# A change to a kernel

A Trainium2 kernel in raw Bass. Each change is traced through the code before it is run; then its result is given, and at the end why.

## The inputs

From the reference program:

~~~python
D_MODEL = 1024
BATCH = 1
SEQ = 256
DEPTH = 2
LRU_WIDTH = 512
LRU_BLOCKS = 8
LRU_BLOCK = LRU_WIDTH // LRU_BLOCKS
LRU_C = 8.0
CONV_WIDTH = 4
RWKV_HEADS = 8
RWKV_HEAD = 64
RWKV_WIDTH = RWKV_HEADS * RWKV_HEAD
W_LORA = 64
A_LORA = 64
G_LORA = 128
LN_X_EPS = 1e-5 * RWKV_HEAD
MLSTM_HEADS = 8
MLSTM_HEAD = 128
MLSTM_WIDTH = MLSTM_HEADS * MLSTM_HEAD
MLSTM_CHUNK = 128
D_FF = 2816
N_EXPERTS = 8
TOP_K = 2
EXPERT_BLOCK = 256
RMS_EPS = 1e-6
EVEN_IN = 2 * LRU_WIDTH + 3 * RWKV_WIDTH + W_LORA + A_LORA + G_LORA
ODD_IN = 2 * MLSTM_WIDTH + 2 * MLSTM_HEADS
kernel_name = 'hybrid_rglru_rwkv7_mlstm_moe'
~~~

The reference program's inputs, by name, type and shape:

~~~text
x: float32 [1, 256, 1024]
l0_norm_mix: float32 [1024]
l0_w_in: float32 [1024, 2816]
l0_conv_w: float32 [4, 512]
l0_conv_b: float32 [512]
l0_gate_a_w: float32 [8, 64, 64]
l0_gate_a_b: float32 [512]
l0_gate_x_w: float32 [8, 64, 64]
l0_gate_x_b: float32 [512]
l0_lru_lambda: float32 [512]
l0_shift_mu: float32 [1792]
l0_w0: float32 [512]
l0_w_up: float32 [64, 512]
l0_a0: float32 [512]
l0_a_up: float32 [64, 512]
l0_g_up: float32 [128, 512]
l0_k_k: float32 [512]
l0_k_a: float32 [512]
l0_r_k: float32 [8, 64]
l0_ln_x_w: float32 [512]
l0_ln_x_b: float32 [512]
l0_w_out: float32 [1024, 1024]
l0_norm_ffn: float32 [1024]
l0_ffn_w1: float32 [1024, 2816]
l0_ffn_w3: float32 [1024, 2816]
l0_ffn_w2: float32 [2816, 1024]
l1_norm_mix: float32 [1024]
l1_w_in: float32 [1024, 2064]
l1_conv_w: float32 [4, 1024]
l1_conv_b: float32 [1024]
l1_wq: float32 [8, 128, 128]
l1_wk: float32 [8, 128, 128]
l1_wv: float32 [8, 128, 128]
l1_ig_b: float32 [8]
l1_fg_b: float32 [8]
l1_mh_norm_w: float32 [1024]
l1_w_out: float32 [1024, 1024]
l1_norm_ffn: float32 [1024]
l1_router: float32 [1024, 8]
l1_moe_w1: float32 [8, 1024, 2816]
l1_moe_w3: float32 [8, 1024, 2816]
l1_moe_w2: float32 [8, 2816, 1024]
final_norm: float32 [1024]
~~~

## The kernel

This version passes the check below. Parts that the changes do not touch are left out, as marked.

~~~python
from contextlib import ExitStack
import numpy as np
import concourse.bass as bass
from concourse import mybir
ALU = mybir.AluOpType
ACT = mybir.ActivationFunctionType
AX = mybir.AxisListType
F32 = mybir.dt.float32
I32 = mybir.dt.int32
U32 = mybir.dt.uint32
U8 = mybir.dt.uint8
P = 128
T = 256
D = 1024
KD = D // P
CH = T // P
# ... lines 17 to 21 left out
NPROD = 7
P1, P6, P5, P7, P4, P2, P3 = range(1, NPROD + 1)
E = 8
HD = 64
# ... lines 26 to 29 left out
SLOTS = 96
# ... lines 31 to 34 left out
STAGES = 2 * E
UNITS = STAGES * KD
PAIRED = E * NB
USLOTS = 10
# ... lines 39 to 42 left out
SMALL = (1, 4, 7)
SMALL_CAP = 64
ORDER = [7] + [SMALL.index(p) if p in SMALL else len(SMALL) + [q for q in range(1, E) if q not in SMALL].index(p) for p in range(1, E)]
# ... lines 46 to 52 left out
    VECS[_name] = NV
    NV += _n
# ... lines 55 to 65 stand in the diff
    c[:, IDENT:IDENT + P] = s == t
    c[:, BLK:BLK + P] = s // HD == t // HD
    c[:, ONES:ONES + P] = 1.0
    c[:, MEAN_D:MEAN_D + P] = 1.0 / D
    c[:, BLKM:BLKM + P] = (s // HD == t // HD) / HD
    c[:, SU:SU + P] = s < t
    c[:, FLOOR:FLOOR + P] = np.where(s <= t, 0.0, 1000.0)
    c[:, IOTA:IOTA + P] = t
# ... lines 74 to 77 left out
    c[:, SHORT:SHORT + E] = [32.0 * (p in SMALL) for p in range(E)]
    c[:, CAPS:CAPS + E] = [SMALL_CAP if p in SMALL else SLOTS for p in range(E)]
    c[:, MEANS + 8] = 1.0 / D
# ... lines 81 to 90 stand in the diff
    c[:, MASKS:MASKS + L] = s < t
    c[:, MASKS + L:MASKS + 2 * L] = s <= t
# ... lines 93 to 100 left out
def hybrid_rglru_rwkv7_mlstm_moe(nc, A, out):
    ctx = ExitStack()
    with ctx:
        def sb(name, shape, dt=F32):
            return ctx.enter_context(nc.sbuf_tensor(name, shape, dt))
        def sem(name):
            return ctx.enter_context(nc.semaphore(name))
        REG = RS * D
        W = sb("W", [P, 3 * REG + D])
# ... lines 110 to 114 left out
        S = sb("S", [P, SLOT9 + 8 * QN])
        cf = sb("cf", [P, NCONST])
        lm = sb("lm", [P, 2 * L], U8)
        vec = sb("vec", [P, NV])
        misc = sb("misc", [P, 96])
        rs = W[:, RC + RS * D:RC + RS * D + T]
        ps = ctx.enter_context(nc.psum_tensor("ps", [P, 8, 512], F32))
        def view(buf, start, pattern, /, **dims):
            n = 1
            for v in dims.values():
                n *= v
            return buf[:, start:start + n].rearrange(pattern, **dims)
        def col(name, j):
            return vec[:, VECS[name] + j:VECS[name] + j + 1]
        def con(at, rows=slice(0, P), n=P):
            return cf[rows, at:at + n]
        WIN_BLOCKS = [(20, 2), (12, 2), (14, 2), (8, 4), (0, 4), (16, 4), (4, 4)]
        win = []
        at = RA
# ... lines 134 to 142 left out
        at = 0
# ... lines 144 to 216 left out
        at = 0
# ... lines 218 to 231 left out
        row = S[0:8, at0:at0 + 10 * T].rearrange("p (n t) -> p n t", n=10)
# ... lines 233 to 236 left out
        at = 0
# ... lines 238 to 243 left out
        SG = view(S, take(E * T), "p (e t) -> p e t", e=E, t=T)
        OH = view(S, take(CH * E * SLOTS), "p (c e s) -> p c e s", c=CH, e=E, s=SLOTS)
        xtok = xn[:, :, :].rearrange("p (c k) t -> p c (k t)", c=CH)
        xsc = x[:, :, :].rearrange("p (c k) t -> p c (k t)", c=CH)
        xback = view(S, SLOT9, "p (c n) -> p c n", c=CH, n=D)
        rowsel = S[:, at - CH * E * SLOTS:at - CH * E * SLOTS + E * SLOTS].rearrange("p (b s) -> p b s", s=32)
        xmv = SG[:, :, :].rearrange("p (c e) t -> p c (e t)", c=CH)
        landed, turned = SG[:, 0:3, :].rearrange("p e t -> p (e t)"), SG[:, 3:6, :].rearrange("p e t -> p (e t)")
        UN = 2 * 4 * QN
        assert at <= PAIR6 + 2 * D <= PAIR4
        slots = [W[:, UN * i:UN * (i + 1)] for i in range(9)] + [S[:, SLOT9:SLOT9 + UN]]
        w13 = [slot.rearrange("p (w q n) -> p w q n", w=2, q=4, n=QN) for slot in slots]
        xg_over = view(W, UN * OVER_SLOTS, "p (e k s) -> p e k s", e=E, k=KD, s=SLOTS)
# ... lines 257 to 260 left out
        ye = W[:, at1:at1 + D]
        rt = W[:, at1 + D:at1 + D + 128].rearrange("p (n e) -> p n e", n=16)
        wrt = view(W, at1 + D - KD * 32, "p (k e) -> p k e", k=KD, e=32)
        parts = dmat[:, 0, 0:T]
# ... lines 265 to 276 stand in the diff
        gidx = sb("gidx", [P, 24], U32)
        chosen_expert = sb("chosen_expert", [1, E], I32)
        srt = hidT[:, :, :, :].rearrange("p b t n -> p (b t n)")
        old4, new4 = [srt[:, i:i + 32].rearrange("p (a e) -> p a e", a=4) for i in (0, 32)]
        key, rank, place = [srt[:, i:i + 8] for i in (64, 72, 80)]
# ... lines 282 to 291 stand in the diff
        in_wo0 = sem("in_wo0")
        in_u = [sem(f"in_u{i}") for i in range(9)] + [in_late]
        in_f13, in_f2 = in_u[0:3], in_u[3:7]
        U_BASE, D_BASE = [4, 4, 3, 1, 1, 1, 1, 0, 0, 3], 1
        in_xm, in_z, in_qkv, in_wo1, in_rt, in_wrt = sem("in_xm"), sem("in_z"), sem("in_qkv"), sem("in_wo1"), sem("in_rt"), sem("in_wrt")
        stored = sem("stored")
# ... lines 298 to 304 stand in the diff
        omm_done, lora_act, kk_sq, kk_sum, kk_root, kk_ready = [sem(n) for n in
            ("omm_done", "lora_act", "kk_sq", "kk_sum", "kk_root", "kk_ready")]
        z_done, sg_done, am_done, a_done, g_done, g_out, cum_done, e_done = [sem(n) for n in
            ("z_done", "sg_done", "am_done", "a_done", "g_done", "g_out", "cum_done", "e_done")]
        lam_exp, sp4_done, lgelu = sem("lam_exp"), sem("sp4_done"), sem("lgelu")
        conv0, lgate, lgate_out, lth, lroot, y_lru = [sem(n) for n in
            ("conv0", "lgate", "lgate_out", "lth", "lroot", "y_lru")]
        ops_done, tr_done, tr_out, pair_done, pair_out, xt_init, m_raw, low_done, scaled = [sem(n) for n in
            ("ops_done", "tr_done", "tr_out", "pair_done", "pair_out", "xt_init", "m_raw", "low_done", "scaled")]
        bonus_out = sem("bonus_out")
        zmm, zcp, xmm, xcp = sem("zmm"), sem("zcp"), sem("xmm"), sem("xcp")
        nv_done, nv_out, u_done, u_out, st_done, st_out, y_done, y_out = [sem(n) for n in
            ("nv_done", "nv_out", "u_done", "u_out", "st_done", "st_out", "y_done", "y_out")]
        ln_mm, ln_c, ln_sq, ln_root, bonus_mm, y_rw = [sem(n) for n in
            ("ln_mm", "ln_c", "ln_sq", "ln_root", "bonus_mm", "y_rw")]
        wo_done, res_done = sem("wo_done"), sem("res_done")
# ... lines 321 to 323 left out
        up_done, silu_done, hid_done, prod = [sem(n) for n in ("up_done", "silu_done", "hid_done", "prod")]
        xw_done, raw_out, tw_done = sem("xw_done"), sem("raw_out"), sem("tw_done")
# ... lines 326 to 332 left out
        gt_done, p1, rows_in, row_m, rows_done, gtr_done, gtok_out = [sem(n) for n in
            ("gt_done", "p1", "rows_in", "row_m", "rows_done", "gtr_done", "gtok_out")]
        xm_out, z_out, conv1, xc_done, qkv_done, qk_out, kv_out = [sem(n) for n in
            ("xm_out", "z_out", "conv1", "xc_done", "qkv_done", "qk_out", "kv_out")]
        kq_done, dlog_done, exp_done, sT_done, nd_done, nd_out = [sem(n) for n in
            ("kq_done", "dlog_done", "exp_done", "sT_done", "nd_done", "nd_out")]
        rden_done, rms_done, yt_done, ytr_done, y1_done = [sem(n) for n in
            ("rden_done", "rms_done", "yt_done", "ytr_done", "y1_done")]
        wrt_done, parts_out, ms_out = sem("wrt_done"), sem("parts_out"), sem("ms_out")
        lg_done, tk_done, tk_out, rt_exp_in, rt_exp, sel_done, pos_done, count_out, slots_done, flag_done = [sem(n) for n in
            ("lg_done", "tk_done", "tk_out", "rt_exp_in", "rt_exp", "sel_done", "pos_done", "count_out", "slots_done", "flag_done")]
        count_done = sem("count_done")
# ... lines 345 to 351 stand in the diff
        in_wf, WF0 = in_wo0, 16
# ... lines 353 to 359 stand in the diff
            s = unit_slot(n, u)
            before = U_BASE[s]
            for m in range(n):
                before += len([v for v in range(UNITS) if unit_slot(m, v) == s])
            return 16 * (before + u // (OVER_SLOTS if n else USLOTS) + 1)
        def pair_slot(n, v):
            return v % (OVER_PAIRS if n else DSLOTS)
        def pair_in(n, v):
            s = pair_slot(n, v)
            before = D_BASE
            for m in range(n):
# ... lines 371 to 377 stand in the diff
            return 0 if n == 0 else 4 * n - 3
        def tiles(n, g):
            return (0, 2) if n == 0 and g // 2 in SMALL else (0, 1, 2)
        def hids(n, g):
            return sum(len(tiles(m, i)) for m in range(n) for i in range(STAGES)) + sum(len(tiles(n, i)) for i in range(g))
        def yts(n):
# ... lines 384 to 391 stand in the diff
            if g in (0, STAGES - 1):
                return ()
# ... lines 394 to 400 stand in the diff
        block = ctx.enter_context(nc.Block())
        TURNS = [("project", i) for i in range(10)] + [("gate", i) for i in range(4)] + [("project", 10)]
# ... lines 403 to 408 left out
        def half(i):
            return slice(HD * i, HD * i + HD)
        def prods(q, i):
            return NPROD * (q - 1) + i
# ... lines 413 to 416 left out
        def _(sp):
# ... lines 418 to 422 left out
            for b, (j0, n) in enumerate(WIN_BLOCKS):
                if b:
                    sp.dma_start(win[b], w[:, :, j0 * P:(j0 + n) * P]).then_inc(in_win[b], 16)
                if b == 1:
                    sp.dma_start(cf[:, ONES:], A["cf"][:, ONES:]).then_inc(in_late, 16)
# ... lines 428 to 439 left out
            for p in range(3, NPAIR):
                if p == 3:
                    sp.wait_ge(up_done, 2)
                else:
                    sp.wait_ge(prod, prods(p - 3, NPROD))
                load13(p)
            sp.wait_ge(prod, prods(8, NPROD))
            load2(1)
            sp.wait_ge(prod, prods(9, NPROD))
            load2(2)
# ... lines 450 to 456 stand in the diff
            sp.wait_ge(prod, prods(NPAIR + 2, NPROD))
            sp.dma_start(wqkv, A["wqkv"].rearrange("p (a h n) -> p a h n", a=3, h=8)).then_inc(in_qkv, 16)
            sp.wait_ge(prod, prods(NPAIR + 3, NPROD))
# ... lines 460 to 475 left out
            def load_u(n, u):
                p, i = divmod(u, 2 * KD)
                src = chosen_rows(u13, p, i, 2 * KD) if p else u13[u]
                sp.dma_start(w13[unit_slot(n, u)], src.rearrange("p (w q n) -> p w q n", w=2, q=4)).then_inc(in_u[unit_slot(n, u)], 16)
# ... lines 480 to 483 left out
            def refill_unit(n, u):
                ahead = OVER_SLOTS if n else USLOTS
                if u + ahead < UNITS:
                    sp.wait_ge(m_u, UNITS * n + u + 1)
# ... lines 488 to 496 left out
            def first_refills():
                for g in range(STAGES):
                    for k in range(KD):
                        refill_unit(0, g * KD + k)
                        if g * KD + k == KD + 2:
                            sp.wait_ge(ix_done, IX0 + 1)
# ... lines 503 to 508 left out
                sp.wait_ge(m_u, LAST + 1)
# ... lines 510 to 547 left out
            with sp.If(over != 0):
                sp.wait_ge(in_wf, WF0 + 16)
                for n in range(1, PASSES):
                    read_experts()
                    sp.wait_ge(m_u, UNITS * n)
                    for i in range(OVER_SLOTS):
                        load_u(n, i)
                    sp.wait_ge(m_d, NB * E * n)
                    for v in range(OVER_PAIRS):
# ... lines 557 to 565 stand in the diff
            for c, i in ((0, 0), (0, 1), (1, 0), (1, 1)):
                sp.wait_ge(xn_done, 3 * KD + 4 + 2 * c + i + 1)
                sp.dma_start(out[c * P:(c + 1) * P, 512 * i:512 * (i + 1)], xtok[:, c, 512 * i:512 * (i + 1)]).then_inc(stored, 16)
# ... lines 569 to 579 stand in the diff
            nc.gpsimd.tensor_copy(XX[:, :, :, :, :].rearrange("p q x j t -> p (q x j) t"),
                                  con(EYE, n=L).unsqueeze(1).broadcast_to([P, 32, L])).then_inc(xt_init, 1)
# ... lines 582 to 585 left out
                                        DSC.rearrange("p j c -> p (j c)").unsqueeze(2).broadcast_to([P, 4 * NC, L]), ALU.mult).then_inc(scaled, 1)
            pool.wait_ge(m_raw, 2)
# ... lines 588 to 600 stand in the diff
            def gather(e):
                if e > 1:
                    pool.wait_ge(xg_done, XG0 + e - 1)
# ... lines 604 to 631 stand in the diff
                return nc.tensor.matmul(o, l, r, start=start, stop=stop, **kw)
            def summed_mean(i, bank, squares):
# ... lines 634 to 636 left out
            def drained(turn):
                kind, i = TURNS[turn]
                if kind == "gate":
                    pe.wait_ge(lgate_out, i + 1)
                elif i in SHIFTED:
# ... lines 642 to 665 left out
            def pair(i):
                c2, kind = divmod(i, 3)
# ... lines 668 to 857 left out
            for i in range(2):
                pe.wait_ge(y_rw, i + 1)
# ... lines 860 to 868 left out
            def product(q, r, first, weights, moving):
# ... lines 870 to 874 left out
                ins.then_inc(prod, 1)
# ... lines 876 to 905 left out
            def down_pair(d):
# ... lines 907 to 916 left out
                ins.then_inc(prod, 1)
# ... lines 918 to 1075 left out
            def gather(n, i):
                e0, e1 = GATHERS[i]
                pe.wait_ge(oh_done, 2 * n + (1 if i == 0 else 2))
                if n:
                    pe.wait_ge(xs_done, XS0 + 2 * CH)
                o, w = (e1 - e0) * SLOTS, KD * n * len(GATHERS)
                for k in range(KD):
                    if i == 0:
                        bank, at = k // 2, (k % 2) * o
                    else:
                        bank, at = 6 + k % 2, 0
                        if k >= 2:
                            pe.wait_ge(m_xg, xgs(n) + 4 + 8 * (i - 1) + k - 1)
                        elif i == 2:
                            pe.wait_ge(m_xg, xgs(n) + 12)
                        else:
                            pe.wait_ge(sg_out, sgs(n) + 3 + k)
                    for c in range(CH):
                        rows = xsc[:, c, :].rearrange("p (m k) -> p k m", k=KD)[:, k, :] if i else xsc[:, c, k * P:(k + 1) * P]
                        ins = mm(ps[:, bank, at:at + o], rows,
                                 OH[:, c, e0:e1, :].rearrange("p e s -> p (e s)"), c == 0, c == 1)
                    if i or k % 2:
                        ins.then_inc(m_gather, 1)
            def slot_rows():
                pe.wait_ge(oh_done, 2)
                for bank, b0, b1 in ((6, 0, 512), (7, 512, E * SLOTS)):
                    for c in range(CH):
                        ins = mm(ps[:, bank, 0:b1 - b0], con(ONES), OH[:, c, :, :].rearrange("p e s -> p (e s)")[:, b0:b1], c == 0, c == 1)
                ins.then_inc(rr_done, 1)
            def scatter_matrices(n):
# ... lines 1106 to 1111 left out
                for i in range(4):
                    if i >= 2:
                        pe.wait_ge(sg_out, sgs(n) + i - 1)
                    for u in range(2):
                        for c in range(CH):
# ... lines 1117 to 1122 stand in the diff
                        pe.wait_ge(m_yout, E)
                    for i in range(2):
                        h = half(i)
                        mm(ps[:, 2 * c + i, :], SG[h, E - 2, c * P:(c + 1) * P], ye[h, 0:512], True, True).then_inc(m_sc, 1)
                    return
                if e == E - 1:
                    pe.wait_ge(m_add, adds(n, e))
                elif c == 0:
                    pe.wait_ge(m_yout, yts(n) + e + 1)
                pe.wait_ge(m_hid, hids(n, min(2 * e + 3, STAGES - 1)) + 1 + c)
                for i in range(2):
                    if e == E - 1 and c == 0:
                        pe.wait_ge(m_yout, yts(n) + e + i + 1)
                        pe.wait_ge(y_half, YH0 + 2 * n + i - 1)
                    ins = mm(ps[:, 2 * c + i, :], SG[:, e, c * P:(c + 1) * P], ye[:, 512 * i:512 * (i + 1)], True, True)
                    if i or e == E - 1:
                        ins.then_inc(m_sc, 1)
            def up(n, g):
                e = g // 2
                if g >= 4 and g % 2 == 0 and n:
                    pe.wait_ge(m_add, adds(n, e - 1))
# ... lines 1144 to 1150 left out
                for k in range(KD):
                    u = g * KD + k
                    pe.wait_ge(in_u[unit_slot(n, u)], unit_in(n, u))
# ... lines 1154 to 1156 left out
                    for t in tiles(n, g):
                        if k == 0 and (n or g):
                            pe.wait_ge(m_hid, hids(*before) + (tiles(*before).index(t) + 1 if t in tiles(*before) else 0))
                        for w in range(2):
                            for q in range(4):
                                ins = mm(ps[32 * q:32 * q + 32, 2 * t + w, 0:QN], rows[:, k, 32 * t:32 * t + 32],
                                         w13[unit_slot(n, u)][:, w, q, :], k == 0, k == KD - 1)
# ... lines 1164 to 1169 stand in the diff
                if p == 0:
# ... lines 1171 to 1176 stand in the diff
                if p == 5:
                    pe.wait_ge(m_ht, hids(n, 2 * e + 2))
# ... lines 1179 to 1181 left out
                for turn in range(2 if n == 0 and e in SMALL else 3):
                    if turn == 2 and n == 0 and e < E - 1:
                        for u in range(2):
                            h, b = divmod(2 * p + u, NB)
                            for g in range(4):
                                ins = mm(ps[32 * g:32 * g + 32, 7, 0:T], hidT[:, h, 1, 32 * b:32 * b + 32], w2p[:, u, T * g:T * (g + 1)],
                                         p == 0 and u == 0, p == NB - 1 and u == 1, skip_group_check=True)
                        continue
                    for g in range(4):
                        i, odd = divmod(g, 2)
                        u, t = (odd, 1) if turn == 2 else (turn, 2 * odd)
                        h, b = divmod(2 * p + u, NB)
                        ins = mm(ps[32 * g:32 * g + 32, 6 + turn // 2, :], hidT[:, h, t, 32 * b:32 * b + 32],
                                 w2p[:, u, 512 * i:512 * (i + 1)], p == 0 and turn != 1, p == NB - 1 and turn != 0,
                                 skip_group_check=True)
# ... lines 1197 to 1235 left out
            with pe.If(over != 0):
                for n in range(1, PASSES):
                    pe.wait_ge(m_add, adds(n, 0))
                    experts(n)
        @block.scalar
        def _(act):
            n = [0]
            def step(ins):
                n[0] += 1
                ins.then_inc(act_seq, 1)
                act.wait_ge(act_seq, n[0])
            A_ = nc.scalar.activation
            act.dma_start(vec[:, :], A["vecs"]).then_inc(in_con, 16)
            act.dma_start(cf[:, 0:ONES], A["cf"][:, 0:ONES]).then_inc(in_con, 16)
# ... lines 1250 to 1274 left out
            A_(mix[0:HD, 12, :], mix[0:HD, 12, :], ACT.Tanh).then_inc(lora_act, 1)
# ... lines 1276 to 1348 left out
            for c in range(NC):
                c2, u = divmod(c, 2)
                act.wait_ge(nv_done, c + 1)
                A_(RHS[half(u), c2, 0].rearrange("p j v -> p (j v)"), ps[half(u), 0, c2 * T:(c2 + 1) * T], ACT.Copy).then_inc(nv_out, 1)
                act.wait_ge(u_done, 2 * c + 1)
                A_(U[half(u), c2, 0].rearrange("p j v -> p (j v)"), ps[half(u), 2, c2 * T:(c2 + 1) * T], ACT.Copy).then_inc(u_out, 1)
# ... lines 1355 to 1367 left out
            for p in range(1, NPAIR):
                act.wait_ge(prod, prods(p, P1))
                A_(u1, ps[:, region(p, 0), 0:T], ACT.Copy).then_inc(u1_out, 1)
                act.wait_ge(prod, prods(p, P2))
# ... lines 1372 to 1375 left out
            for d in range(ND):
                act.wait_ge(prod, prods(NPAIR + d, P1))
# ... lines 1378 to 1428 left out
            def tokens_out(i):
                for c in range(CH):
                    act.wait_ge(tk_done, 2 * i + c + 1)
                    A_(xtok[:, c, 512 * i:512 * (i + 1)], ps[:, 4 + 2 * i + c, :], ACT.Copy).then_inc(tk_out, 1)
# ... lines 1433 to 1458 left out
                    A_(sil[:, i % 2, :], ps[:, 2 * t, 0:QN], ACT.Silu).then_inc(m_silu, 1)
            def expert_out(n, e):
# ... lines 1461 to 1467 stand in the diff
                        A_(ye[:, 0:512], ps[:, 6, :], ACT.Copy)
                        A_(ye[:, 512:768], ps[:, 7, 0:T], ACT.Copy).then_inc(m_yout, 1)
                    return
                act.wait_ge(m_sc, adds(n, e))
                for i in range(2):
                    for b2 in range(1 if e == E - 1 else 2):
                        ins = A_(ye[64 * b2:64 * b2 + 64, 512 * i:512 * (i + 1)], ps[64 * i:64 * i + 64, 6 + b2, :], ACT.Copy)
                    if i or e == E - 1:
                        ins.then_inc(m_yout, 1)
# ... lines 1477 to 1502 left out
            with act.If(over != 0):
                for turn in range(1, PASSES):
                    expert_out(turn - 1, E - 1)
                    if turn == 1:
                        act.wait_ge(in_xr, XR0 + 32)
# ... lines 1508 to 1512 left out
                act.wait_ge(m_sc, adds(PASSES, 0))
            A_(misc[:, 86:87], con(EPS, n=1), ACT.Sqrt)
            expert_out(0, E - 1)
            for c, i in ((0, 0), (0, 1), (1, 0), (1, 1)):
                act.wait_ge(xn_done, 3 * KD + 2 * c + i + 1)
                A_(junk[:, 2 * c + i, :], xtok[:, c, 512 * i:512 * (i + 1)], ACT.Square, accum_out=fsum[:, 2 * c + i:2 * c + i + 1]).then_inc(sq_done, 1)
# ... lines 1519 to 1522 left out
        def _(dve):
            V = nc.vector
            n = {}
            def step(ins, s=dve_seq):
                n[s.name] = n.get(s.name, 0) + 1
                ins.then_inc(s, 1)
                dve.wait_ge(s, n[s.name])
# ... lines 1530 to 1580 left out
            V.tensor_scalar(misc[:, 24:28], SP4, -2.0, None, ALU.mult).then_inc(sp4_done, 1)
# ... lines 1582 to 1625 left out
            def pair(i):
                c2, kind = divmod(i, 3)
# ... lines 1628 to 1689 left out
            for c in range(NC):
                c2, u = divmod(c, 2)
                dve.wait_ge(nv_done, c + 1)
                V.tensor_copy(RHS[half(u), c2, 1].rearrange("p j v -> p (j v)"), ps[half(u), 1, c2 * T:(c2 + 1) * T]).then_inc(nv_out, 1)
# ... lines 1694 to 1696 left out
                V.tensor_copy(U[half(u), c2, 1].rearrange("p j v -> p (j v)"), ps[half(u), 3, c2 * T:(c2 + 1) * T]).then_inc(u_out, 1)
# ... lines 1698 to 1712 left out
            for i in range(2):
# ... lines 1714 to 1720 left out
                V.tensor_tensor(xn[:, 4 + 2 * i:6 + 2 * i, :], y1f[:, j0, :], gate_rw[:, j0, :], ALU.mult).then_inc(y_rw, 1)
# ... lines 1722 to 1789 left out
            for p in range(1, NPAIR):
# ... lines 1791 to 1794 left out
                dve.wait_ge(prod, prods(p, P6))
# ... lines 1796 to 1798 left out
                dve.wait_ge(prod, prods(p, P7))
# ... lines 1800 to 1805 left out
                dve.wait_ge(prod, prods(p, P4))
                V.tensor_tensor(both[2], pair_of(u3), pair_of(r[3]), ALU.add)
                dve.wait_ge(prod, prods(p, P3))
# ... lines 1809 to 1818 left out
            for d in range(ND):
# ... lines 1820 to 1827 left out
                dve.wait_ge(prod, prods(q, P6))
# ... lines 1829 to 1834 left out
                dve.wait_ge(prod, prods(q, P7))
# ... lines 1836 to 1842 left out
                dve.wait_ge(prod, prods(q, P4))
# ... lines 1844 to 1846 left out
                dve.wait_ge(prod, prods(q, P2))
                V.tensor_tensor(x11, x11, r[0], ALU.add).then_inc(res_done, 1)
                scaled_tile(2 * d)
                dve.wait_ge(prod, prods(q, P3))
# ... lines 1851 to 1948 left out
            iota8 = cf[:, IOTA:IOTA + 8]
# ... lines 1950 to 1968 left out
            def gather_matrices(es, scaled):
                for e in es:
                    for c in range(CH):
                        if scaled:
                            ins = V.tensor_scalar(OH[:, c, e, :], con(IOTA, n=SLOTS), rt[:, 14 + c, e:e + 1], rt[:, 6, 4 + c:5 + c], ALU.is_equal, ALU.mult)
                        else:
                            ins = V.tensor_scalar(OH[:, c, e, :], con(IOTA, n=SLOTS), rt[:, 14 + c, e:e + 1], None, ALU.is_equal)
                ins.then_inc(oh_done, 1)
# ... lines 1977 to 1983 stand in the diff
                    for c in range(CH):
                        ins = V.tensor_scalar(OHg[:, e, c, :], con(order), rt[:, 14 + c, e:e + 1], rt[:, 8 + c, e:e + 1], ALU.is_equal, ALU.mult)
# ... lines 1986 to 1990 left out
            V.tensor_copy(old4[:, 3, :], iota8)
            dve.wait_ge(count_done, 1)
            step(V.tensor_copy(old4[:, 2, :], ps[:, 4, 0:8]), count_out)
            step(V.scalar_tensor_tensor(key, old4[:, 2, :], float(E), con(FIRST_KEY, n=E), ALU.mult, ALU.add))
            step(V.tensor_tensor(less, across(key), key.unsqueeze(2).broadcast_to([P, E, E]), ALU.is_lt))
            step(V.reduce_sum(rank, less, AX.X))
            step(V.tensor_tensor(perm, across(rank), con(RANKS, n=E).unsqueeze(2).broadcast_to([P, E, E]), ALU.is_equal))
# ... lines 1998 to 2006 left out
            step(V.tensor_scalar(rt[:, 6, 3:4], rt[:, 6, 2:3], 0.0, None, ALU.is_gt))
            V.tensor_copy(flag[0:1, 0:1], rt[0:1, 6, 3:4]).then_inc(flag_done, 1)
            step(V.tensor_scalar(old4[:, 0:2, :], new4[:, 0:2, :], 31.5, None, ALU.is_gt))
            step(V.tensor_tensor(old4[:, 0:2, :], old4[:, 0:2, :], con(SHORT, n=E).unsqueeze(1).broadcast_to([P, CH, E]), ALU.mult))
            step(V.tensor_tensor(rt[:, 14:16, :], new4[:, 0:2, :], old4[:, 0:2, :], ALU.add))
            for c in range(CH):
                for k in range(2):
                    ins = V.tensor_scalar(chosen[:, c, k, :], iota8, rt[:, 4 + c, k:k + 1], None, ALU.is_equal)
# ... lines 2015 to 2026 stand in the diff
            step(V.tensor_scalar(rt[:, 7, 0:2], rt[:, 6, 0:2], 1.0, None, ALU.add))
            step(V.reciprocal(rt[:, 7, 0:2], rt[:, 7, 0:2]))
            step(V.tensor_tensor(rt[:, 7, 2:4], rt[:, 7, 0:2], rt[:, 6, 0:2], ALU.mult))
            for c in range(CH):
                V.tensor_scalar(rt[:, 8 + c, :], iota8, rt[:, 4 + c, 0:1], rt[:, 7, c:c + 1], ALU.is_equal, ALU.mult)
                ins = V.tensor_scalar(rt[:, 10 + c, :], iota8, rt[:, 4 + c, 1:2], rt[:, 7, 2 + c:3 + c], ALU.is_equal, ALU.mult)
# ... lines 2033 to 2038 left out
            def slots():
                dve.wait_ge(rr_done, RR0 + 1)
                V.tensor_tensor(rowsel[:, 0:16, :], ps[:, 6, :].rearrange("p (b s) -> p b s", s=32),
                                con(PICK, n=32).unsqueeze(1).broadcast_to([P, 16, 32]), ALU.mult)
# ... lines 2043 to 2071 stand in the diff
                                          vec[:, w0:w0 + KD].unsqueeze(2).broadcast_to([P, KD, 32]), ALU.mult)
                ins.then_inc(xg_done, 1)
            def add(n, e, c):
                dve.wait_ge(m_sc, adds(n, e) + c + 1)
                V.tensor_tensor(xtok[:, c, :], xtok[:, c, :], ps[:, 2 * c:2 * c + 2, :].rearrange("p b n -> p (b n)"), ALU.add).then_inc(m_add, 1)
            def add_half(first, c, i, done):
                dve.wait_ge(m_sc, first + 2 * c + i + 1)
                return V.tensor_tensor(xtok[:, c, 512 * i:512 * (i + 1)], xtok[:, c, 512 * i:512 * (i + 1)], ps[:, 2 * c + i, :], ALU.add).then_inc(done, 1)
            def last_out(n):
                dve.wait_ge(m_d, NB * E * (n + 1))
                for i in range(2):
                    V.tensor_copy(ye[64:128, 512 * i:512 * (i + 1)], ps[64 * i:64 * i + 64, 7, :]).then_inc(y_half, 1)
# ... lines 2084 to 2098 left out
            def experts(n):
                hidden(n, 0)
                if n == 0:
                    slots()
                if n == 0:
                    gathered(1)
                hidden(n, 1)
                if n == 0:
# ... lines 2107 to 2125 stand in the diff
                for c, i in ((0, 0), (0, 1), (1, 0), (1, 1)):
                    add_half(adds(n, E - 1), c, i, m_add)
                dve.wait_ge(m_add, adds(n + 1, 0))
# ... lines 2129 to 2131 left out
            with dve.If(over != 0):
                dve.wait_ge(xs_done, XS0 + CH)
                for turn in range(1, PASSES):
                    added(turn - 1)
                    V.tensor_scalar(rt[:, 14:16, :], rt[:, 14:16, :], -float(SLOTS), None, ALU.add).then_inc(pos_shifted, 1)
# ... lines 2137 to 2141 left out
                dve.wait_ge(m_sc, adds(PASSES, 0))
                dve.wait_ge(in_wf, WF0 + 32)
            def scaled(c, i):
                o = slice(512 * i, 512 * (i + 1))
                V.scalar_tensor_tensor(xtok[:, c, o], xtok[:, c, o], frec[:, c:c + 1], wrow[:, o], ALU.mult, ALU.mult).then_inc(xn_done, 1)
# ... lines 2147 to 2170 left out
    for name, at in VECS.items():
# ... lines 2172 to 2220 left out
~~~

## The check

Each version is built for the chip and then run in the instruction-level simulator with its race detector on. The run must end, and the outputs must be finite and agree with the reference within bounds. A version can fail by a data race, a semaphore race, a deadlock, NaN or inf, wrong values, a read of memory that it has not written, or a refusal by the build. The simulator fills memory that was never written with NaN and refuses most reads of bytes that still belong to an earlier tile.

## Change 1, to the kernel above

~~~diff
--- before.py
+++ after.py
@@ -55,11 +55,10 @@
 EPS, MEAN_D, ONES, BLK, IDENT, BLKM, SU, FLOOR, IOTA, ROWS = [2 * (i > 0) + P * (i - (i > 0)) for i in range(10)]
 MASKS, LOW, EYE = ROWS + P, ROWS + 2 * P, ROWS + 2 * P + (LV - 1) * L
 MEANS, PICK = EYE + L, EYE + L + 32
-TOK, QUARTER, SIDE, EVEN, ODD, SPARE6, SPARE7 = [PICK + 32 + i for i in (0, 2, 3, 4, 5, 6, 7)]
+TOK, QUARTER, EVEN, ODD = [PICK + 32 + i for i in (0, 2, 4, 5)]
 RANKS, FIRST_KEY, SHORT, CAPS = [PICK + 40 + E * i for i in range(4)]
 ROWS_LAST = PICK + 40 + 4 * E
 NCONST = ROWS_LAST + P
-YROWS = 2 * T + 1
 def constants():
     s, t = np.arange(P)[:, None], np.arange(P)[None, :]
     c = np.zeros((P, NCONST), np.float32)
@@ -81,10 +80,8 @@
     c[:, PICK:PICK + 32] = s % 32 == np.arange(32)[None, :]
     p = np.arange(P)
     c[:, TOK], c[:, TOK + 1] = p + 1, p + 1 + P
-    c[:, QUARTER], c[:, SIDE] = p // 32, p // 64
+    c[:, QUARTER] = p // 32 - 4
     c[:, EVEN], c[:, ODD] = (p // 32) % 2 == 0, (p // 32) % 2 == 1
-    c[:, SPARE6] = 8 * T
-    c[:, SPARE7] = 16 * T
     c[:, EPS] = 1e-6
     c[:, EPS + 1] = 1e-5 * HD
     s, t = s % L, np.arange(L)[None, :]
@@ -265,12 +262,12 @@
         assert at1 + D + 128 <= 3 * REG + D
         LAST = UNITS - KD
         wrow = slots[LAST % USLOTS][:, 0:D]
-        yback = [slots[(LAST - 2 + a) % USLOTS][:, D * c:D * (c + 1)] for a in range(2) for c in range(CH)]
+        slot_sel = [cf[:, MASKS:MASKS + T], cf[:, MASKS + T:MASKS + 2 * T], ye[:, 768:768 + T]]
+        token_of = (rt[:, 0:2, :], rt[:, 12:14, :], rt[:, 10:12, :])
         fsum, ftot, frec = misc[:, 88:92], misc[:, 92:94], misc[:, 94:96]
         junk = hidT[:, :, :, :].rearrange("p b t n -> p (b t n)")[:, 0:2048].rearrange("p (c n) -> p c n", c=4)
         vrow, tok4 = misc[:, 0:24], misc[:, 24:48]
-        v6, t6, t7 = misc[:, 48:56], misc[:, 56:64], misc[:, 64:72]
-        zero = S[:, 11584:11584 + D]
+        v6 = misc[:, 48:56]
         gb = sb("gb", [8, 2])
         idx = sb("idx", [P, CH, 8], U32)
         flag = sb("flag", [1, 1], I32)
@@ -282,10 +279,8 @@
         less, perm = [srt[:, i:i + 64].rearrange("p (a e) -> p a e", a=8) for i in (96, 160)]
         moved = srt[:, 256:512].rearrange("p (a b e) -> p a b e", a=4, b=8)
         chosen = srt[:, 512:544].rearrange("p (c k e) -> p c k e", c=CH, k=2)
-        sidx = idx
-        y_rows = nc.dram_tensor("y_rows", (YROWS, D), F32, kind="Internal").ap()
         m_rows = nc.dram_tensor("m_rows", (8, T), F32, kind="Internal").ap()
-        x_rows = nc.dram_tensor("x_rows", (T + 1, D), F32, kind="Internal").ap()
+        x_rows = nc.dram_tensor("x_rows", (T, D), F32, kind="Internal").ap()
         in_x, in_con, in_late = sem("in_x"), sem("in_con"), sem("in_late")
         in_d = [sem(f"in_d{i}") for i in range(7)] + [in_x]
         in_win = in_d[0:7]
@@ -298,7 +293,7 @@
         in_x2, in_win2, in_small0 = in_xm, in_z, in_wo1
         in_m, IM0 = in_con, 32
         in_xr, XR0 = in_xm, 32
-        dve_seq, act_seq, pool_seq = sem("dve_seq"), sem("act_seq"), sem("pool_seq")
+        dve_seq, act_seq = sem("dve_seq"), sem("act_seq")
         sq_done, mean_done, root_done, xn_done = sem("sq_done"), sem("mean_done"), sem("root_done"), sem("xn_done")
         zeroed, sum_done = sem("zeroed"), sem("sum_done")
         proj, part, mixed, lgact = sem("proj"), sem("part"), sem("mixed"), sem("lgact")
@@ -345,7 +340,7 @@
         oh_done, ohg_done, sgt_done, sg_out = [sem(n) for n in ("oh_done", "ohg_done", "sgt_done", "sg_out")]
         m_u, m_silu, m_hid, m_ht, m_d, m_yout, m_sc, m_add, m_gather, m_xg = [sem(n) for n in
             ("m_u", "m_silu", "m_hid", "m_ht", "m_d", "m_yout", "m_sc", "m_add", "m_gather", "m_xg")]
-        pool_io, g_in, y_sent = sem("pool_io"), sem("g_in"), sem("y_sent")
+        pool_io, g_in, sel_made = sem("pool_io"), sem("g_in"), sem("sel_made")
         pos_shifted, PS0 = flag_done, 1
         xs_done, XS0 = lam_exp, 1
         y_half, YH0 = xt_init, 1
@@ -353,7 +348,7 @@
         rr_done, RR0 = z_done, 1
         ix_done, IX0 = sp4_done, 1
         xg_done, XG0 = omm_done, 3
-        ADDS = 4
+        ADDS = 4 * E
         def unit_slot(n, u):
             return u % (OVER_SLOTS if n else USLOTS)
         def unit_in(n, u):
@@ -371,7 +366,7 @@
                 before += len([i for i in range(PAIRED) if pair_slot(m, i) == s])
             return 16 * (before + v // (OVER_PAIRS if n else DSLOTS) + 1)
         def adds(n, e):
-            return 0 if n == 0 else ADDS + (2 * E + 2) * (n - 1) + 2 * e
+            return 4 * e if n == 0 else ADDS + (2 * E + 2) * (n - 1) + 2 * e
         def xgs(n):
             return 0 if n == 0 else 20 * n - 16
         def sgs(n):
@@ -384,8 +379,6 @@
             return 0 if n == 0 else (E + 1) * n - 1
         def gins(e):
             return sum(16 * len(tiles(0, 2 * i)) for i in range(1, e + 1))
-        def sents(e):
-            return sum(16 if i in SMALL else 32 for i in range(e))
         SQ = {"mix0": 0, "ffn0": 1, "mix1": 2, "ffn1": 3, "final": 4}
         def pairs_behind(g, k):
             e, turns = (g - 1) // 2, {}
@@ -394,7 +387,7 @@
             if g == 1:
                 turns = {3: (0,), 5: (1,), 6: (2,), 7: (3, 4)}
             elif g % 2:
-                turns = {1: (0,), 3: (1,), 5: (2,), 7: (3, 4)}
+                turns = {2: (0,), 4: (1,), 5: (2,), 7: (3, 4)}
             else:
                 turns = {1: (5,), 2: (6,), 4: (7,), 5: (8,), 7: (9, 10)}
             return [(e, p) for p in turns.get(k, ())]
@@ -450,7 +443,6 @@
             w = A["l1_w_in"].rearrange("(k p) n -> p k n", p=P)
             sp.wait_ge(prod, prods(NPAIR, NPROD))
             sp.dma_start(wxm, w[:, :, 0:D]).then_inc(in_xm, 16)
-            sp.wait_ge(pool_io, 16 * 5)
             sp.dma_start(wgt, A["wgt"].rearrange("p (k n) -> p k n", k=KD)).then_inc(in_rt, 16)
             sp.wait_ge(prod, prods(NPAIR + 1, NPROD))
             load2(3)
@@ -557,9 +549,9 @@
                         load_d(n, v)
                     if n == 1:
                         sp.wait_ge(m_add, adds(1, 0))
-                        sp.wait_ge(pool_io, 16 * 11)
+                        sp.wait_ge(pool_io, 16 * CH)
                         for c in range(CH):
-                            sp.dma_start(xback[:, c, :], x_rows[1 + P * c:1 + P * (c + 1), :]).then_inc(in_xr, 16)
+                            sp.dma_start(xback[:, c, :], x_rows[P * c:P * (c + 1), :]).then_inc(in_xr, 16)
                     refills(n)
                 sp.wait_ge(m_u, UNITS * PASSES)
                 sp.dma_start(wrow, A["wf"].broadcast_to([P, D])).then_inc(in_wf, 16)
@@ -569,11 +561,6 @@
             sp.wait_ge(stored, 16 * 4)
         @block.gpsimd
         def _(pool):
-            n = [0]
-            def step(ins):
-                n[0] += 1
-                ins.then_inc(pool_seq, 1)
-                pool.wait_ge(pool_seq, n[0])
             nc.gpsimd.memset(lxp[:, :, 0:3], 0.0).then_inc(zeroed, 1)
             pool.wait_ge(in_late, 48)
             pool.wait_ge(proj, 1)
@@ -588,13 +575,6 @@
             for lv in range(2, LV):
                 nc.gpsimd.tensor_tensor(ML[:, lv - 1].rearrange("p q j t -> p (q j) t"), M[:, :, :, :].rearrange("p q j t -> p (q j) t"),
                                         con(LOW + (lv - 1) * L, n=L).unsqueeze(1).broadcast_to([P, 16, L]), ALU.mult).then_inc(low_done, 1)
-            pool.wait_ge(y_rw, 2)
-            pool.wait_ge(prod, prods(2, NPROD))
-            step(nc.gpsimd.memset(zero, 0.0))
-            pool.dma_start(x_rows[0:1, :], zero[0:1, :]).then_inc(pool_io, 16)
-            for i in range(2 * CH):
-                pool.dma_start(y_rows[1 + P * i:1 + P * (i + 1), :], zero).then_inc(pool_io, 16)
-            pool.wait_ge(pool_io, 16 * 5)
             pool.wait_ge(res_done, 16)
             nc.gpsimd.memset(xmp[:, :, 0:3], 0.0).then_inc(zeroed, 1)
             nc.gpsimd.memset(vx[:, :, :, P:P + 1], 1.0).then_inc(zeroed, 1)
@@ -604,28 +584,13 @@
                 for b in tiles(0, 2 * e):
                     nc.gpsimd.indirect_dma_start(landed[:, T * b:T * (b + 1)], None, x_rows.rearrange("r (i n) -> (r i) n", i=4),
                                                  bass.IndirectOffsetOnAxis(ap=gidx[:, 3 * e + b:3 * e + b + 1], axis=0),
-                                                 bounds_check=4 * (T + 1) - 1, oob_is_err=False).then_inc(g_in, 16)
+                                                 bounds_check=4 * T - 1, oob_is_err=False).then_inc(g_in, 16)
             pool.wait_ge(xs_done, XS0 + CH)
             for c in range(CH):
-                pool.dma_start(x_rows[1 + P * c:1 + P * (c + 1), :], xmv[:, c, :]).then_inc(pool_io, 16)
-            pool.wait_ge(pool_io, 16 * 7)
+                pool.dma_start(x_rows[P * c:P * (c + 1), :], xmv[:, c, :]).then_inc(pool_io, 16)
             pool.wait_ge(ix_done, IX0 + 1)
-            for e in range(1, 3):
+            for e in range(1, E):
                 gather(e)
-            for e in range(E - 1):
-                pool.wait_ge(m_yout, e + 1)
-                nc.gpsimd.indirect_dma_start(y_rows.rearrange("r (h n) -> (r h) n", h=2), bass.IndirectOffsetOnAxis(ap=sidx[:, 0, e:e + 1], axis=0),
-                                             ye[:, 0:512], None, bounds_check=2 * YROWS - 1, oob_is_err=False).then_inc(y_sent, 16)
-                if e not in SMALL:
-                    nc.gpsimd.indirect_dma_start(y_rows.rearrange("r (h n) -> (r h) n", h=4), bass.IndirectOffsetOnAxis(ap=sidx[:, 1, e:e + 1], axis=0),
-                                                 ye[:, 512:768], None, bounds_check=4 * YROWS - 1, oob_is_err=False).then_inc(y_sent, 16)
-                if e + 3 < E:
-                    gather(e + 3)
-            pool.wait_ge(y_sent, sents(E - 1))
-            pool.wait_ge(in_u[unit_slot(0, UNITS - 1)], unit_in(0, UNITS - 1))
-            for a in range(2):
-                for c in range(CH):
-                    pool.dma_start(yback[2 * a + c], y_rows[1 + T * a + P * c:1 + T * a + P * (c + 1), :]).then_inc(pool_io, 16)
         @block.tensor
         def _(pe):
             def mm(o, l, r, start, stop, **kw):
@@ -1117,6 +1082,23 @@
                             ins = nc.tensor.transpose(ps[:, 6 + i % 2, u * T + c * P:u * T + (c + 1) * P], OHg[:, 2 * i + u, c, :], con(IDENT))
                     ins.then_inc(sgt_done, 1)
             def scatter(n, e, c):
+                if n == 0 and e < E - 1:
+                    if c == 0:
+                        pe.wait_ge(m_yout, e + 1)
+                        pe.wait_ge(sel_made, e + 1)
+                    else:
+                        pe.wait_ge(m_add, adds(0, e) + 2)
+                    t = slice(c * P, (c + 1) * P)
+                    for i in range(2):
+                        ins = mm(ps[:, 6 + i, :], slot_sel[0][half(i), t], ye[half(i), 0:512], True, e in SMALL, skip_group_check=True)
+                        if e in SMALL:
+                            ins.then_inc(m_sc, 1)
+                    for odd in range(2) if e not in SMALL else ():
+                        for i in range(2):
+                            ins = mm(ps[:, 6 + i, T * odd:T * odd + T], slot_sel[1 + odd][half(i), t], ye[half(i), 512:768], False, odd == 1, skip_group_check=True)
+                            if odd:
+                                ins.then_inc(m_sc, 1)
+                    return
                 if n == 0:
                     if c == 0:
                         pe.wait_ge(m_hid, hids(0, STAGES))
@@ -1164,6 +1146,8 @@
                     ins.then_inc(m_u, 1)
                     if n == 0 and g == 0 and k < 2:
                         gather_first(k + 2)
+                    if n == 0 and g % 2 and g >= 3 and k < CH:
+                        scatter(0, (g - 3) // 2, k)
                     for e2, p in pairs_behind(g, k) if n == 0 else ():
                         down(0, e2, p)
             def down(n, e, p):
@@ -1171,6 +1155,8 @@
                     pe.wait_ge(m_ht, hids(n, 2 * e + 1))
                     if n or e:
                         pe.wait_ge(m_yout, yts(n) + e)
+                    if n == 0 and e:
+                        pe.wait_ge(m_add, adds(0, e))
                     if n == 0 and e == 0:
                         pe.wait_ge(ix_done, IX0 + 1)
                         pe.wait_ge(sg_out, 1)
@@ -1461,7 +1447,7 @@
                 act.wait_ge(m_d, NB * (E * n + e + 1))
                 if n == 0:
                     if e:
-                        act.wait_ge(y_sent, sents(e))
+                        act.wait_ge(m_sc, adds(0, e))
                     if e in SMALL:
                         A_(ye[:, 0:512], ps[:, 6, :], ACT.Copy).then_inc(m_yout, 1)
                     else:
@@ -1977,7 +1963,7 @@
             def row_matrices(es):
                 for e in es:
                     for c in range(CH):
-                        ins = V.tensor_scalar(OH[:, c, e, :], con(IOTA, n=SLOTS), rt[:, 14 + c, e:e + 1], rt[:, c, e:e + 1], ALU.is_equal, ALU.mult)
+                        ins = V.tensor_scalar(OH[:, c, e, :], con(IOTA, n=SLOTS), rt[:, 14 + c, e:e + 1], con(TOK + c, n=1), ALU.is_equal, ALU.mult)
                 return ins
             def scatter_rows(es, order):
                 for e in es:
@@ -2015,12 +2001,6 @@
             step(ins)
             step(V.tensor_tensor(chosen, chosen, place.unsqueeze(1).unsqueeze(1).broadcast_to([P, CH, 2, E]), ALU.mult))
             step(V.reduce_sum(rt[:, 4:6, 0:2], chosen, AX.X))
-            for c in range(CH):
-                ins = V.tensor_scalar(rt[:, c, :], iota8, rt[:, 4 + c, 1:2], float(T), ALU.is_equal, ALU.mult)
-            step(ins)
-            for c in range(CH):
-                ins = V.tensor_scalar(rt[:, c, :], rt[:, c, :], con(TOK + c, n=1), None, ALU.add)
-            step(ins)
             step(V.tensor_tensor(rt[:, 6, 0:2], rt[:, 2:4, 1], rt[:, 2:4, 0], ALU.subtract))
             step(V.tensor_tensor(rt[:, 6, 0:2], rt[:, 6, 0:2], rt[:, 6, 4:6], ALU.mult), rt_exp_in)
             dve.wait_ge(rt_exp, 1)
@@ -2043,29 +2023,40 @@
                 step(V.tensor_tensor(rowsel[:, 16:24, :], ps[:, 7, 0:T].rearrange("p (b s) -> p b s", s=32),
                                      con(PICK, n=32).unsqueeze(1).broadcast_to([P, 8, 32]), ALU.mult))
                 step(V.reduce_sum(vrow, rowsel, AX.X))
-                step(V.tensor_scalar(tok4, vrow, T + 0.5, -float(T), ALU.is_gt, ALU.mult))
-                step(V.tensor_tensor(tok4, tok4, vrow, ALU.add))
                 vr = vrow.rearrange("p (e b) -> p e b", b=3)
                 step(V.tensor_scalar(v6, vr[:, :, 0], con(EVEN, n=1), None, ALU.mult))
+                for c in range(CH):
+                    for odd in range(2):
+                        ins = V.tensor_scalar(token_of[1 + odd][:, c, :], vr[:, :, 1], con((EVEN, ODD)[odd], n=1), None, ALU.mult)
+                step(ins)
                 step(V.scalar_tensor_tensor(v6, vr[:, :, 2], con(ODD, n=1), v6, ALU.mult, ALU.add))
-                V.tensor_scalar(t6, v6, 0.0, con(SPARE6, n=1), ALU.is_equal, ALU.mult)
-                step(V.tensor_scalar(t7, vr[:, :, 1], 0.0, con(SPARE7, n=1), ALU.is_equal, ALU.mult))
-                V.scalar_tensor_tensor(t6, v6, 2.0, t6, ALU.mult, ALU.add)
-                step(V.scalar_tensor_tensor(t7, vr[:, :, 1], 4.0, t7, ALU.mult, ALU.add))
-                V.tensor_scalar(sidx[:, 0, :], t6, con(SIDE, n=1), None, ALU.add)
-                V.tensor_scalar(sidx[:, 1, :], t7, con(QUARTER, n=1), None, ALU.add)
+                for c in range(CH):
+                    V.tensor_scalar(token_of[0][:, c, :], v6, -1.0 - P * c, None, ALU.add)
+                    for odd in range(2):
+                        V.tensor_scalar(token_of[1 + odd][:, c, :], token_of[1 + odd][:, c, :], -1.0 - P * c, None, ALU.add)
+                step(V.tensor_scalar(tok4, vrow, 0.0, 8.0 * T, ALU.is_equal, ALU.mult))
+                step(V.tensor_scalar(vrow, vrow, 4.0, con(QUARTER, n=1), ALU.mult, ALU.add))
+                V.tensor_tensor(gidx[:, :], tok4, vrow, ALU.add)
                 dve.wait_ge(sgt_done, 1)
-                dve.wait_ge(pool_io, 16 * 7)
+                dve.wait_ge(pool_io, 16 * CH)
                 V.tensor_copy(SG[:, E - 2, :], ps[:, 7, T:2 * T]).then_inc(sg_out, 1)
-                step(V.tensor_scalar(vrow[:, 0:21], tok4[:, 0:21], 0.0, 8.0 * T, ALU.is_equal, ALU.mult))
-                step(V.tensor_scalar(tok4, tok4, 4.0, con(QUARTER, n=1), ALU.mult, ALU.add))
-                V.tensor_copy(gidx[:, 21:24], tok4[:, 21:24])
-                V.tensor_tensor(gidx[:, 0:21], tok4[:, 0:21], vrow[:, 0:21], ALU.add).then_inc(ix_done, 1)
+                V.memset(landed, 0.0).then_inc(ix_done, 1)
+            def slots_of(e):
+                for a in range(1 if e in SMALL else 3):
+                    for c in range(CH):
+                        ins = V.tensor_scalar(slot_sel[a][:, c * P:(c + 1) * P], con(IOTA), token_of[a][:, c, e:e + 1], None, ALU.is_equal)
+                ins.then_inc(sel_made, 1)
+            def scattered(e, c):
+                for i in range(2):
+                    o = slice(512 * i, 512 * (i + 1))
+                    dve.wait_ge(m_sc, adds(0, e) + 2 * c + i + 1)
+                    V.scalar_tensor_tensor(xtok[:, c, o], ps[:, 6 + i, :], rt[:, 8 + c, e:e + 1], xtok[:, c, o], ALU.mult, ALU.add).then_inc(m_add, 1)
             def gathered(e):
                 dve.wait_ge(g_in, gins(e))
                 for b in tiles(0, 2 * e):
                     ins = V.transpose(turned[:, T * b:T * (b + 1)], landed[:, T * b:T * (b + 1)])
                 step(ins)
+                V.memset(landed, 0.0)
                 w0 = VECS["moe_norm"]
                 for b in tiles(0, 2 * e):
                     ins = V.tensor_tensor(xg[:, (e + 1) % 2, :, 32 * b:32 * b + 32], turned[:, T * b:T * (b + 1)].rearrange("p (k s) -> p k s", k=KD),
@@ -2107,19 +2098,17 @@
                     gathered(2)
                 for e in range(E):
                     if e < E - 1:
+                        if n == 0:
+                            slots_of(e)
                         hidden(n, 2 * e + 2)
+                        for c in range(CH) if n == 0 else ():
+                            scattered(e, c)
                         hidden(n, 2 * e + 3)
                         if n == 0 and e + 3 < E:
                             gathered(e + 3)
                         if n:
                             for c in range(CH):
                                 add(n, e, c)
-                    elif n == 0:
-                        dve.wait_ge(pool_io, 16 * 11)
-                        for a in range(2):
-                            for c in range(CH):
-                                ins = V.scalar_tensor_tensor(xtok[:, c, :], yback[2 * a + c], rt[:, 7, 2 * a + c:2 * a + c + 1], xtok[:, c, :], ALU.mult, ALU.add)
-                            step(ins)
                 if n:
                     last_out(n)
             def added(n):
~~~

### Trace

1. The hunks in order.
 - Constants: SIDE, SPARE6, SPARE7 and YROWS go; `QUARTER` becomes `p // 32 - 4`.
 - Views: `yback`, `t6`, `t7`, `zero`, `sidx` and `y_rows` go; `slot_sel` (512 columns of `cf` and `ye[:, 768:1024]`) and `token_of` (`rt` rows 0:2, 12:14, 10:12) come. `x_rows` loses its zero row.
 - Semaphores: `pool_seq` and `y_sent` go, `sel_made` comes.
 - Counts: `ADDS = 4 * E`, `adds(0, e) = 4e`; odd stages 3 to 13 run pairs 0 and 1 at k = 2 and 4.
 - sp: `pool_io` waits change. Pool: zeroing, row scatter and read-back go; gathers 1 to 7 run in a row.
 - PE: new `scatter` branch on banks 6 and 7, its call in `up`, a wait in `down`.
 - ACT: `y_sent` becomes `m_sc`.
 - DVE: `slots`, `slots_of`, `scattered`, memsets of `landed`; the final add of `yback` goes.

2. Index arithmetic. `row_matrices` now weights by `con(TOK + c, n=1)`, so a filled slot gives `vrow = t + 1` and an empty one 0. `gidx = 4*vrow + p//32 - 4`, plus 2048 when empty. Token 0, quarter 0 gives 0; token 255, quarter 3 gives 1023, equal to `bounds_check=4 * T - 1`. Empty gives 2044 to 2047, out of bounds and skipped under `oob_is_err=False`. No value is negative. `vr` is consumed before `vrow` is overwritten, and both `tok4` and `vrow` are stepped.

3. Does a skipped row leave stale bytes? `V.memset(landed, 0.0).then_inc(ix_done, 1)` precedes gather(1). The memset in `gathered(e)` follows the stepped transposes and precedes the instruction that raises `xg_done`, on which gather(e+1) waits (`XG0 + e - 1`). Padding is therefore zero, and unused rows of `ye` are finite.

4. Is `landed` still a DMA source at that first memset? `xmv` covers all of `SG`, and pool writes `x_rows` from it. DVE waits `pool_io, 16 * CH`, both DMAs at their full count, before touching `SG`. The pool's own wait for them was removed, but gather(1) waits on `ix_done`, raised behind that DVE wait. The Trainium skill's DMA page makes the full completion count the order that a dependent DMA needs; it is there through DVE. sp also waits `16 * CH` before `xback`.

5. Where does `slot_sel` lie? ROWS is 1026, MASKS 1154, LOW 1282. The RWKV code puts `c2*T` inside one 512-column bank, which suggests four chunks of L = 64, consistent with two masks in one P block. With LV = 6, EYE is 1602 and MEANS 1666. MASKS + 2T = 1666, so exactly MASKS, LOW and EYE are overwritten, with MEANS and PICK intact. LV itself is left out. The visible readers of LOW and EYE are early pool instructions.

6. `ye[:, 768:1024]` was also `wrt`, the router weights, read before routing completes. For experts 0 to 6 ACT writes only columns 0:768. Expert 7 writes all 1024, but waits `m_sc >= 28`, which follows every read of `slot_sel[2]`.

7. Layout of the product. In bank 6, g = 0..3 holds tile 0, tile 2, tile 0, tile 2, with column half g//2. `half(i)` thus holds output columns 512i with slots of tiles 0 and 2, matching `v6` by EVEN and ODD. In bank 7, group g holds tile 1 and columns 256g, so i = g//2 and odd = g%2. `slot_sel[1 + odd]` is nonzero only in that parity, and its target is `ps[:, 6+i, T*odd:...]`. The masked side gives -1 - 128c, never equal to an iota. The values are right.

8. Accumulation. The first matmul of each bank has start True over all 512 columns; the quarter products follow with start False. By the Trainium skill's PSUM page the start clears only that bank's bits and the following writes add. Row groups 0-63 go to bank 6 and 64-127 to bank 7, so the two row tiles do not share a bank within the group.

9. PSUM ordering, e = 0. Down(0) ends in stage 2, ACT copies out and raises `m_yout` to 1, and PE scatters at stage 3, k = 0. `m_sc` becomes 1 and 2 on the last matmul of banks 6 and 7. DVE reads bank 6 at 1 while PE may still write bank 7, a different bank. c = 1 waits `m_add >= 2`. Down(0, 1, 0), now at k = 2, waits `m_add >= 4`. No bank is shared at once.

10. Middle and last trips. e = 3: scatter in stage 9, `m_sc` 13 to 16; down(4) waits 16. e = 6: stage 15, `m_sc` 25 to 28. Expert 7 adds four, giving 32 = ADDS = adds(1, 0), which the DVE, sp and overflow waits use. `add_half` uses first = 28.

11. Deadlock? DVE runs `slots_of(e)`, hidden(2e+2), scattered, hidden(2e+3). Beside its weight loads, PE within stage 2e+3 needs `sel_made`, `m_yout` e+1, the `m_add` counts that scattered(e, c) raises, and DVE past hidden(2e+2), which depends on the finished stage 2e+2. The old code already awaited `m_yout` in stages 3 to 13 through `down(e+1, 0)`, so ACT copied out before that stage's Silu. At stage 15 `pairs_behind` returns (), so scatter(6) is the first such wait there; ACT's calling loop is left out. The separate calls for E - 1 suggest a uniform loop over e < 7, where this holds too.

12. WAR on the selectors: `slots_of(e+1)` follows `scattered(e, 1)`, which has seen all four `m_sc` of e. `token_of` is written before later steps in `slots`, so its scalars are complete. ACT rewriting `ye` waits `m_sc >= 4e`. Successive adds into `xtok` are ordered by `m_add` through PE's next down and back by `m_sc`.

13. Are the gates complete? `scattered` uses `rt[:, 8+c, e]`, the same factor `scatter_rows` uses for any expert, so it covers both choices. The lines that merge rows 10:12 into it are left out. `slots` overwrites rows 10:12 after that point.

14. Pool's removed waits: the `xmp` memset still waits `res_done, 16`, and sp's `wgt` load still follows `prods(NPAIR, NPROD)`. The waits removed there only served `zero` and the DMAs from it, which are gone. Gathers 3 to 7 no longer wait for `m_yout`; their `xg_done` waits guard `landed`, and `gathered(e+3)` writes the `xg` half whose stage hidden(2e+3) has just finished.

15. No fault follows from the printed lines. The riskiest new access is the scatter into banks 6 and 7 between two down products, closed by `pe.wait_ge(m_add, adds(0, e))` in `down` and the `m_yout` wait in `scatter`. What remains open is ACT's unseen loop at stage 15 and LV. The forecast is a pass.

Verdict before the run: it passes the check (chance of passing: 82 in 100).

### Result

The version passed the check. It also gave the right result on a Trainium2 chip.

## Why change 1 passed

A near version failed with a data race:

~~~text
PsumBankConflict: PSUM bank conflict (core 0): PE WRITE(ps) and the earlier PE WRITE(ps) both use PSUM bank 6, partitions 0-31, and nothing orders them: the earlier instruction is PE instruction #2896 and engine PE is only synchronized with PE instructions through #2877. PSUM collision: two Tensor Engine matmuls from different row tiles (stationary operands at SBUF partitions 0 and 32, tiling mode 32x128) write the same PSUM bank quadrant (partitions 0-127 and 0-127) without ordering. The PE array runs different row tiles of one tiling mode concurrently; on trn2 this is NRT error 1004 (PSUM_COLLISION) at 4 or more fp32 columns per matmul and silently wrong sums at 1-2 columns.
[cut]
~~~

From that version to this one:

~~~diff
--- before.py
+++ after.py
@@ -263,6 +263,6 @@
         LAST = UNITS - KD
         wrow = slots[LAST % USLOTS][:, 0:D]
-        slot_sel = view(cf, MASKS, "p (s t) -> p s t", s=2, t=T)
-        token_of = (rt[:, 0:2, :], rt[:, 12:14, :])
+        slot_sel = [cf[:, MASKS:MASKS + T], cf[:, MASKS + T:MASKS + 2 * T], ye[:, 768:768 + T]]
+        token_of = (rt[:, 0:2, :], rt[:, 12:14, :], rt[:, 10:12, :])
         fsum, ftot, frec = misc[:, 88:92], misc[:, 92:94], misc[:, 94:96]
         junk = hidT[:, :, :, :].rearrange("p b t n -> p (b t n)")[:, 0:2048].rearrange("p (c n) -> p c n", c=4)
@@ -1091,11 +1091,10 @@
                     t = slice(c * P, (c + 1) * P)
                     for i in range(2):
-                        ins = mm(ps[:, 6 + i, :], slot_sel[half(i), 0, t], ye[half(i), 0:512], True, e in SMALL, skip_group_check=True)
+                        ins = mm(ps[:, 6 + i, :], slot_sel[0][half(i), t], ye[half(i), 0:512], True, e in SMALL, skip_group_check=True)
                         if e in SMALL:
                             ins.then_inc(m_sc, 1)
                     for odd in range(2) if e not in SMALL else ():
                         for i in range(2):
-                            g = slice(HD * i + 32 * odd, HD * i + 32 * odd + 32)
-                            ins = mm(ps[:, 6 + i, T * odd:T * odd + T], slot_sel[g, 1, t], ye[g, 512:768], False, odd == 1, skip_group_check=True)
+                            ins = mm(ps[:, 6 + i, T * odd:T * odd + T], slot_sel[1 + odd][half(i), t], ye[half(i), 512:768], False, odd == 1, skip_group_check=True)
                             if odd:
                                 ins.then_inc(m_sc, 1)
@@ -2027,8 +2026,13 @@
                 vr = vrow.rearrange("p (e b) -> p e b", b=3)
                 step(V.tensor_scalar(v6, vr[:, :, 0], con(EVEN, n=1), None, ALU.mult))
+                for c in range(CH):
+                    for odd in range(2):
+                        ins = V.tensor_scalar(token_of[1 + odd][:, c, :], vr[:, :, 1], con((EVEN, ODD)[odd], n=1), None, ALU.mult)
+                step(ins)
                 step(V.scalar_tensor_tensor(v6, vr[:, :, 2], con(ODD, n=1), v6, ALU.mult, ALU.add))
                 for c in range(CH):
                     V.tensor_scalar(token_of[0][:, c, :], v6, -1.0 - P * c, None, ALU.add)
-                    V.tensor_scalar(token_of[1][:, c, :], vr[:, :, 1], -1.0 - P * c, None, ALU.add)
+                    for odd in range(2):
+                        V.tensor_scalar(token_of[1 + odd][:, c, :], token_of[1 + odd][:, c, :], -1.0 - P * c, None, ALU.add)
                 step(V.tensor_scalar(tok4, vrow, 0.0, 8.0 * T, ALU.is_equal, ALU.mult))
                 step(V.tensor_scalar(vrow, vrow, 4.0, con(QUARTER, n=1), ALU.mult, ALU.add))
@@ -2039,7 +2043,7 @@
                 V.memset(landed, 0.0).then_inc(ix_done, 1)
             def slots_of(e):
-                for a in range(1 if e in SMALL else 2):
+                for a in range(1 if e in SMALL else 3):
                     for c in range(CH):
-                        ins = V.tensor_scalar(slot_sel[:, a, c * P:(c + 1) * P], con(IOTA), token_of[a][:, c, e:e + 1], None, ALU.is_equal)
+                        ins = V.tensor_scalar(slot_sel[a][:, c * P:(c + 1) * P], con(IOTA), token_of[a][:, c, e:e + 1], None, ALU.is_equal)
                 ins.then_inc(sel_made, 1)
             def scattered(e, c):
~~~

The likeliest break was the three-tile scatter, which accumulates tile 1's columns into banks 6 and 7 on top of `ye[half(i), 0:512]`. In the passing version every matmul takes `half(i)`: rows 0-63 write only bank 6 and rows 64-127 only bank 7. The two quarter products of a bank are kept apart by zeros, not by partition slices: `token_of[1 + odd]` is multiplied by EVEN or ODD, so rows of the other parity hold `-1.0 - P * c`, which never equals an iota.

The near version sliced `g = slice(HD * i + 32 * odd, HD * i + 32 * odd + 32)`. Its operands started at partitions 0 and 32 and wrote bank 6 at `T * odd`, with no wait between them. The message names exactly that: row tiles at partitions 0 and 32, tiling mode 32x128, bank 6. Disjoint columns did not help. The rule is in the message and the PSUM page: different row tiles of one mode may not write one bank × quadrant at once.

Across experts `pe.wait_ge(m_add, adds(0, e))` in `down`, and between the two token chunks of one expert `pe.wait_ge(m_add, adds(0, e) + 2)` in `scatter`, keep the banks from reuse before DVE has read them.

The trace in hindsight. The forecast was right. Step 8 decided it: "the two row tiles do not share a bank within the group". Steps 7 and 9 supplied the parity mask and the bank waits.

Step 6 is false in "Expert 7 writes all 1024": 7 is in `SMALL`, so in pass 0 `expert_out` writes only `ye[:, 0:512]` and returns. Its conclusion holds all the same, since no ACT copy of pass 0 reaches columns 768:1024.

In step 3, `XG0 + e - 1` is the count that gather(e) awaits; gather(e+1) awaits `XG0 + e`. Step 5 rested on a guessed L and LV, step 11 on ACT's unseen loop, step 13 on unseen merging of `rt` rows 10:12. The pass settles these doubts for the runs made.

To carry over. To carry over: when a change accumulates several partial-partition matmuls into one PSUM bank, list each operand's start partition and each matmul's tiling mode: different row tiles of one tiling mode writing one bank × quadrant need ordering, even at disjoint columns; otherwise give them separate banks or one common row tile, as here with a zero mask.
